# HGRN2 layer: per-token self scores moved from PE transposes to a Vector block transpose, partial sums and one small matmul, with scratch buffers shared

A Trainium2 kernel in raw Bass, reviewed for correctness before it was run.

## The reference

~~~python
import jax, jax.numpy as jnp
from jax import lax
import numpy as np
D_MODEL = 1024
BATCH = 1
SEQ = 1024
DEPTH = 2
N_MIXERS = 2
RMS_EPS = 1e-6
SB_HEADS = 8
SB_HEAD_DIM = D_MODEL // SB_HEADS
SB_WIDTH = SB_HEADS * SB_HEAD_DIM
Q_BLOCK = 128
HG_HEAD_K = 128
HG_HEADS = D_MODEL // HG_HEAD_K
HG_HEAD_V = D_MODEL // HG_HEADS
HG_KEY_WIDTH = HG_HEADS * HG_HEAD_K
HG_VALUE_WIDTH = HG_HEADS * HG_HEAD_V
CHUNK = 64
kernel_name = "hybrid_stickbreaking_hgrn2_trunk"
def rms_norm(x, gain):
    xf = x.astype(jnp.float32)
    y = xf * lax.rsqrt(jnp.mean(xf * xf, axis=-1, keepdims=True) + RMS_EPS)
    return (y * gain.astype(jnp.float32)).astype(x.dtype)
def split_heads(t, n_heads):
    b, s, _ = t.shape
    return t.reshape(b, s, n_heads, -1).transpose(0, 2, 1, 3)
def merge_heads(t):
    b, h, s, d = t.shape
    return t.transpose(0, 2, 1, 3).reshape(b, s, h * d)
def stick_breaking_attention(q, k, v):
    seq = q.shape[2]
    scale = q.shape[-1] ** -0.5
    outs = []
    for blk in range(seq // Q_BLOCK):
        start = blk * Q_BLOCK
        end = start + Q_BLOCK
        qb = q[:, :, start:end]
        kb = k[:, :, :end]
        vb = v[:, :, :end]
        z = jnp.einsum('bhtd,bhsd->bhts', qb, kb).astype(jnp.float32) * scale
        t_idx = start + jnp.arange(Q_BLOCK)[:, None]
        s_idx = jnp.arange(end)[None, :]
        causal = s_idx < t_idx
        log_beta = jax.nn.log_sigmoid(z)
        log_skip_j = jnp.where(causal, jax.nn.log_sigmoid(-z), 0.0)
        log_skip = lax.cumsum(log_skip_j, axis=3, reverse=True) - log_skip_j
        weights = jnp.where(causal, jnp.exp(log_beta + log_skip), 0.0)
        outs.append(jnp.einsum('bhts,bhsd->bhtd', weights.astype(vb.dtype), vb))
    return jnp.concatenate(outs, axis=2)
def hgrn2_chunkwise(q, log_f, k, i):
    b, h, s, dk = q.shape
    dv = i.shape[-1]
    n = s // CHUNK
    def to_chunks(a):
        return a.astype(jnp.float32).reshape(b, h, n, CHUNK, a.shape[-1]).transpose(2, 0, 1, 3, 4)
    qc, gc, kc, ic = to_chunks(q), to_chunks(log_f), to_chunks(k), to_chunks(i)
    incl = jnp.tril(jnp.ones((CHUNK, CHUNK), dtype=bool))[None, None, :, :, None]
    def step(state, xs):
        qb, gb, kb, ib = xs
        g_cum = jnp.cumsum(gb, axis=2)
        rel = g_cum[:, :, :, None, :] - g_cum[:, :, None, :, :]
        decay = jnp.exp(jnp.where(incl, rel, -jnp.inf))
        scores = jnp.einsum('bhtd,bhsd,bhtsd->bhts', qb, kb, decay)
        o_intra = jnp.einsum('bhts,bhsv->bhtv', scores, ib)
        o_inter = jnp.einsum('bhtd,bhdv->bhtv', qb * jnp.exp(g_cum), state)
        g_last = g_cum[:, :, -1:, :]
        new_state = (jnp.exp(g_last[:, :, 0, :])[..., None] * state
                     + jnp.einsum('bhsd,bhsv->bhdv', kb * jnp.exp(g_last - g_cum), ib))
        return new_state, o_intra + o_inter
    state0 = jnp.zeros((b, h, dk, dv), jnp.float32)
    _, oc = lax.scan(step, state0, (qc, gc, kc, ic))
    return oc.transpose(1, 2, 0, 3, 4).reshape(b, h, s, dv).astype(i.dtype)
def stick_breaking_layer(h, norm_gain, w_in, q_gain, k_gain, w_out):
    u = rms_norm(h, norm_gain)
    proj = u @ w_in
    q, k, v, gate = jnp.split(proj, 4, axis=-1)
    q = rms_norm(split_heads(q, SB_HEADS), q_gain)
    k = rms_norm(split_heads(k, SB_HEADS), k_gain)
    v = split_heads(v, SB_HEADS)
    o = merge_heads(stick_breaking_attention(q, k, v))
    return (o * jax.nn.silu(gate)) @ w_out
def hgrn2_layer(h, norm_gain, w_in, o_gain, w_out, lower_bound):
    u = rms_norm(h, norm_gain)
    proj = u @ w_in
    q, f_pre, i, gate = jnp.split(
        proj, [HG_KEY_WIDTH, 2 * HG_KEY_WIDTH, 2 * HG_KEY_WIDTH + HG_VALUE_WIDTH], axis=-1)
    q = split_heads(jax.nn.silu(q), HG_HEADS)
    f_pre = split_heads(f_pre, HG_HEADS).astype(jnp.float32)
    lb = lower_bound.astype(jnp.float32).reshape(HG_HEADS, 1, HG_HEAD_K)
    log_f = jnp.logaddexp(jnp.log(lb), jnp.log1p(-lb) + jax.nn.log_sigmoid(f_pre))
    k_in = -jnp.expm1(log_f)
    o = hgrn2_chunkwise(q, log_f, k_in, split_heads(i, HG_HEADS))
    o = merge_heads(rms_norm(o, o_gain))
    return (o * jax.nn.silu(gate)) @ w_out
def setup_inputs(seed: int = 0) -> dict:
    key = jax.random.key(seed)
    ks = jax.random.split(key, 12)
    n_a = (DEPTH + 1) // 2
    n_b = DEPTH // 2
    def normal(k, shape, scale):
        return jax.random.normal(k, shape, jnp.float32) * scale
    return {
        "x": normal(ks[0], (BATCH, SEQ, D_MODEL), 1.0),
        "sb_norm": 1.0 + normal(ks[1], (n_a, D_MODEL), 0.02),
        "sb_w_in": normal(ks[2], (n_a, D_MODEL, 4 * SB_WIDTH), D_MODEL ** -0.5),
        "sb_q_gain": 1.0 + normal(ks[3], (n_a, SB_HEAD_DIM), 0.02),
        "sb_k_gain": 1.0 + normal(ks[4], (n_a, SB_HEAD_DIM), 0.02),
        "sb_w_out": normal(ks[5], (n_a, SB_WIDTH, D_MODEL), SB_WIDTH ** -0.5),
        "hg_norm": 1.0 + normal(ks[6], (n_b, D_MODEL), 0.02),
        "hg_w_in": normal(ks[7], (n_b, D_MODEL, 2 * HG_KEY_WIDTH + 2 * HG_VALUE_WIDTH), D_MODEL ** -0.5),
        "hg_o_gain": 1.0 + normal(ks[8], (n_b, HG_HEAD_V), 0.02),
        "hg_w_out": normal(ks[9], (n_b, HG_VALUE_WIDTH, D_MODEL), HG_VALUE_WIDTH ** -0.5),
        "hg_lb_logits": normal(ks[10], (DEPTH, HG_KEY_WIDTH), 0.1),
    }
def reference(x, sb_norm, sb_w_in, sb_q_gain, sb_k_gain, sb_w_out,
              hg_norm, hg_w_in, hg_o_gain, hg_w_out, hg_lb_logits):
    lb_p = jax.nn.softmax(hg_lb_logits.astype(jnp.float32), axis=0)
    lb_table = jnp.cumsum(lb_p, axis=0) - lb_p[0]
    h = x
    for layer in range(DEPTH):
        j = layer // N_MIXERS
        if layer % N_MIXERS == 0:
            h = h + stick_breaking_layer(h, sb_norm[j], sb_w_in[j], sb_q_gain[j],
                                         sb_k_gain[j], sb_w_out[j])
        else:
            h = h + hgrn2_layer(h, hg_norm[j], hg_w_in[j], hg_o_gain[j], hg_w_out[j],
                                lb_table[layer])
    return h
_drawn_inputs = setup_inputs
def setup_inputs(seed=0):
    import zlib
    import numpy as np
    out = dict(_drawn_inputs(seed))
    spreads = {}
    factors = {'sb_norm': 4.118,
     'sb_q_gain': 8.0,
     'sb_k_gain': 8.0,
     'hg_norm': 3.879,
     'hg_o_gain': 5.51,
     'hg_lb_logits': 8.0}
    for name, (base, spread) in spreads.items():
        noise = np.random.default_rng([zlib.crc32(name.encode()), seed]).standard_normal(out[name].shape)
        drawn = base * np.exp(spread * noise) if base else spread * noise
        out[name] = __import__('jax').numpy.asarray(drawn.astype(out[name].dtype))
    for name, factor in factors.items():
        out[name] = (out[name] * factor).astype(out[name].dtype)
    return out
~~~

## The kernel before

This version passed the check below.

Parts that the change does not touch are left out, as marked.

~~~python
from contextlib import ExitStack
import concourse.bass as bass
from concourse import mybir
ALU = mybir.AluOpType
ACT = mybir.ActivationFunctionType
AX = mybir.AxisListType
F32 = mybir.dt.float32
F32R = mybir.dt.float32r
I32 = mybir.dt.int32
P = 128
D_MODEL = 1024
SEQ = 1024
KT = D_MODEL // P
TILES = SEQ // P
HEADS = D_MODEL // P
HALF = 512
RMS_EPS = 1e-6
LEVELS = [1, 2, 4, 8, 16, 32, 64]
MIRRORED_FROM = TILES // 2
def matmul_exact(pe, out, w_hi, w_lo, m_hi, m_lo, start, stop):
    pe.matmul(out, w_hi, m_hi, start=start, stop=False, skip_group_check=True)
    pe.matmul(out, w_hi, m_lo, start=False, stop=False, skip_group_check=True)
    return pe.matmul(out, w_lo, m_hi, start=False, stop=stop, skip_group_check=True)
def build_trunk(nc, x, sb_norm, sb_w_in, sb_q_gain, sb_k_gain, sb_w_out,
# ... lines 25 to 27 left out
    mixed = nc.dram_tensor("mixed_scratch", (2, HEADS, P, SEQ), F32).ap()
    h1 = nc.dram_tensor("h1_scratch", (SEQ, D_MODEL), F32).ap()
    w_out_hi = nc.dram_tensor("w_out_hi_scratch", (2, D_MODEL, D_MODEL), F32).ap()
    w_out_lo = nc.dram_tensor("w_out_lo_scratch", (2, D_MODEL, D_MODEL), F32).ap()
    with ExitStack() as ctx:
        def sb(name, shape, dt=F32, into=ctx):
            return into.enter_context(nc.sbuf_tensor(name, shape, dt))
# ... lines 35 to 51 left out
        def link(tag):
            def sem(name):
                return ctx.enter_context(nc.semaphore(f"{tag}_{name}"))
# ... lines 55 to 69 left out
        p_proj = [ctx.enter_context(nc.psum_tensor(f"p_proj{i}", [P, 4, P], F32)) for i in range(2)]
        p_pair = [ctx.enter_context(nc.psum_tensor(f"p_pair{i}", [P, 4, P], F32)) for i in range(2)]
        hg_w = {name: [ctx.enter_context(nc.semaphore(f"g_{name}{i}")) for i in range(4)]
                for name in ("w_loaded", "w_hi_ready", "w_ready")}
        hg_w["proj_done"] = ctx.enter_context(nc.semaphore("g_proj_done"))
        with ExitStack() as first_layer:
# ... lines 76 to 87 left out
            next_hi = ctx.enter_context(nc.sbuf_tensor("next_hi", [P, KT, SEQ], F32R, side="right"))
            next_lo = ctx.enter_context(nc.sbuf_tensor("next_lo", [P, KT, SEQ], F32R, side="right"))
            w_qf_hi = ctx.enter_context(nc.sbuf_tensor("w_qf_hi", [P, KT, 2, P], F32R, side="right"))
            w_qf_lo = ctx.enter_context(nc.sbuf_tensor("w_qf_lo", [P, KT, 2, P], F32R, side="right"))
# ... lines 92 to 105 left out
EARLY = HEADS - 2
# ... lines 107 to 222 left out
def build_attention(nc, c, small_inputs, x, gain, stage, m_in, link, w_in, w_out, ut_hi, ut_lo,
                    w_qkv_hi, w_qkv_lo, w_gate_hi, w_gate_lo, parts, p_proj, p_pair, mixed):
    Z_UNITS = [1, 1, 1, 1, 2, 2, 2, 2]
    ENDS = [sum(Z_UNITS[:i + 1]) for i in range(TILES)]
    UNITS = ENDS[-1]
    NAT, GATE = TILES, 2
# ... lines 229 to 232 left out
    USES = NAT + GATE
    PAIRS = TILES // 2
    FIRST = {"before": {}, "after": {}}
    PLAIN = {"before": {i: [("scores", 0, i)] for i in range(TILES)},
             "after": {i: ([("outputs", 0, (i - 3) // 2)] if i >= 3 and i % 2 == 1 else []) +
                       ([("turn", 0, i - 1)] if 1 <= i <= TILES else []) for i in range(USES)}}
    SQUEEZED = {"before": {0: [("scores", 0, 0), ("scores", 0, 1)],
# ... lines 240 to 257 left out
    LAST = {"before": {0: [("scores", 0, 7), ("row", 0, 0), ("row", 0, 1), ("outputs", 0, 2), ("mixed", 0, 2),
# ... lines 259 to 263 left out
    IN_ORDER = [("qkv", i) for i in range(NAT)] + [("gate", half) for half in range(GATE)]
    GATE_EARLY = IN_ORDER[:6] + [("gate", 0), ("qkv", 6), ("qkv", 7), ("gate", 1)]
    SPLIT_AT = [5, 6, 7, 9]
    with ExitStack() as ctx:
        def sb(name, shape, dt=F32):
            return ctx.enter_context(nc.sbuf_tensor("a_" + name, shape, dt))
        def psum(name, shape):
            return ctx.enter_context(nc.psum_tensor("a_" + name, shape, F32))
        def sem(name):
            return ctx.enter_context(nc.semaphore("a_" + name))
# ... lines 274 to 589 left out
        def _(dve):
# ... lines 591 to 622 left out
            def weigh(h, i):
# ... lines 624 to 628 left out
                dve.tensor_tensor_scan(chain, chain, diagonal[:, SEQ - width:SEQ + 1][:, ::-1], 0.0, ALU.mult,
                                       ALU.add).then_inc(scan_done, 1)
                dve.wait_ge(scan_done, TILES * h + i + 1)
                dve.tensor_tensor(beta[i % 2][:, 0:width], beta[i % 2][:, 0:width],
                                  skip[i % 2][:, 1:width + 1], ALU.mult).then_inc(weights_ready, 1)
            def attend(h, b, plan, when, i):
                for what, d, tile in plan[when].get(i, []):
# ... lines 636 to 662 left out
            def gate_outputs(h, b, g):
# ... lines 664 to 666 left out
                dve.tensor_tensor(gated[b][:, cols], gated[b][:, cols],
                                  p_o[:, :, :].rearrange("p a b -> p (a b)"),
                                  ALU.mult).then_inc(o_gated, 1)
            def finish_gate(n, nb, i, t):
                cols = slice(t * HALF, (t + 1) * HALF)
                dve.wait_ge(gate_sigmoid, GATE * n + t + 1)
                dve.tensor_tensor(gated[nb][:, cols], gated[nb][:, cols], p_wide[i % 2],
                                  ALU.mult).then_inc(gate_ready, 1)
            def step(h, b, plan, projects):
                n, nb = h + 1, 1 - b
                for i in range(USES):
# ... lines 678 to 681 left out
                    if known_first(n) and i == 1:
                        dve.wait_ge(qk_gains_loaded, 16 * 2)
                        dve.scalar_tensor_tensor(out=c["qk_gain"][:, :], in0=c["q_gain"][:, :],
                                                 scalar=float(P) ** 0.5, in1=c["k_gain"][:, :],
                                                 op0=ALU.mult, op1=ALU.mult).then_inc(dve_made, 1)
                    if known_first(n) and i == NAT:
                        dve.wait_ge(small_loaded, 16 * 3)
# ... lines 689 to 693 left out
                    if projects and i >= 3 and i % 2 == 1:
# ... lines 695 to 702 left out
                        dve.scalar_tensor_tensor(out=kt_lo[nb][:, cols],
                                                 in0=bank[:, 2:4, :].rearrange("p a b -> p (a b)"),
                                                 scalar=c["qk_gain"][:, 0:1], in1=kt_hi[nb][:, cols].bitcast(F32),
                                                 op0=ALU.mult, op1=ALU.subtract).then_inc(qk_ready, 1)
                    kind, t = projection(plan, i)
                    if projects and kind == "qkv":
# ... lines 709 to 744 left out
        def _(pool):
            def rms_of_x(i):
                pool.wait_ge(x_sum_ready, i + 1)
                pool.tensor_scalar(x_mean_sq[i % 2][:, :], x_sum_sq[i % 2][:, :], 1.0 / D_MODEL, RMS_EPS,
                                   ALU.mult, ALU.add).then_inc(x_mean_ready, 1)
                pool.wait_ge(x_mean_ready, i + 1)
                if i >= 2:
# ... lines 752 to 754 left out
            pool.memset(c["minus_half"][:, :], -0.5).then_inc(pool_made, 1)
            pool.memset(c["ident"][:, :], 0.0).then_inc(pool_made, 1)
            pool.wait_ge(pool_made, 2)
            pool.affine_select(out=c["ident"][:, :], in_=c["ident"][:, :], compare_op=ALU.not_equal, fill=1.0,
# ... lines 759 to 762 left out
            for i in range(2):
                pool.memset(skip[i][:, SEQ:SEQ + 1], 1.0).then_inc(pool_made, 1)
            pool.memset(diagonal[:, :], 0.0).then_inc(pool_made, 1)
            rms_of_x(1)
            def step(h, b, plan, projects):
# ... lines 768 to 770 left out
                for i in range(NAT):
                    if known_first(n) and i + 2 < TILES:
                        rms_of_x(i + 2)
                    if known_first(n) and i == NAT - 1:
                        pool.wait_ge(pool_made, 7)
                        pool.tensor_copy(diagonal[:, SEQ - P:SEQ], c["ident"][:, :]).then_inc(pool_made, 1)
                    rms = inv_rms[nb][i]
                    pool.wait_ge(sums_ready, 2 * (NAT * n + i) + 2)
                    if i >= 2 or not known_first(n):
                        pool.wait_ge(rms_ready, NAT * n + i - 1)
                    pool.tensor_tensor(mean_sq[i % 2][:, :], sum_sq[i % 2][:, :], c["head_eps"][:, 0:2],
                                       ALU.add).then_inc(mean_ready, 1)
                    pool.wait_ge(mean_ready, NAT * n + i + 1)
                    if not (isinstance(n, int) and n < 2):
# ... lines 785 to 787 left out
                    pool.wait_ge(k_ready, 2 * (NAT * n + i) + 1)
                    pool.tensor_tensor(rms[:, 2:3], rms[:, 0:1], c["minus_one"][:, :], ALU.mult).then_inc(rms_ready, 1)
                    pool.wait_ge(raw_ready, NAT * n + i + 1)
                    if i >= 4 or not known_first(n):
                        pool.wait_ge(qk_turned, PAIRS * n + (i - 4) // 2 + 1)
                    pool.tensor_tensor(k_scaled[i % 4][:, :], raw[i % 4][:, 1, :], rms[:, 1:2].to_broadcast([P, P]),
                                       ALU.mult).then_inc(k_ready, 1)
            heads(pool, step)
        @block.tensor
# ... lines 797 to 948 left out
def build_output_projection(nc, tag, c, stage, m_in, link, mixed, w_hi, w_lo, residual, dst,
# ... lines 950 to 955 left out
    with ExitStack() as ctx:
        def sb(name, shape, dt=F32):
            return ctx.enter_context(nc.sbuf_tensor(f"{tag}_{name}", shape, dt))
        def sem(name):
            return ctx.enter_context(nc.semaphore(f"{tag}_{name}"))
# ... lines 961 to 963 left out
        if gain is not None:
# ... lines 965 to 970 left out
            turned = [ctx.enter_context(nc.psum_tensor(f"{tag}_turned{i}", [P, 4, P], F32)) for i in range(2)]
# ... lines 972 to 1054 left out
        def _(dve):
# ... lines 1056 to 1061 left out
            def add_residual(i):
                dve.wait_ge(r_loaded[i % 2], 16 * (i // 2 + 1))
                for half in range(2):
                    cols = slice(half * HALF, (half + 1) * HALF)
                    dve.wait_ge(y_done, 2 * i + half + 1)
                    dve.tensor_tensor(h_tile[i][:, cols], h_tile[i][:, cols],
                                      p_y[(2 * i + half) % 4], ALU.add).then_inc(h_ready, 1)
            add_residual(0)
            for i in range(TILES + 1):
# ... lines 1071 to 1081 left out
                if gain is not None and i < TILES:
# ... lines 1083 to 1088 left out
                    dve.scalar_tensor_tensor(out=normed[i % 2][:, :], in0=h_tile[i],
                                             scalar=inv_rms[i % 2][:, 0:1], in1=gain_rows[:, :],
                                             op0=ALU.mult, op1=ALU.mult).then_inc(normed_ready, 1)
                if gain is not None and i + 3 < TILES:
                    mixed_lo(i + 3)
# ... lines 1094 to 1102 left out
        def _(pool):
            if gain is None:
                return
            for i in range(TILES):
                pool.wait_ge(sum_ready, i + 1)
                pool.tensor_scalar(mean_sq[i % 2][:, :], sum_sq[i % 2][:, :], 1.0 / D_MODEL, RMS_EPS,
                                   ALU.mult, ALU.add).then_inc(mean_ready, 1)
                pool.wait_ge(mean_ready, i + 1)
                if i >= 2:
# ... lines 1112 to 1162 left out
                project_first_half(0, KT)
                project_first_half(1, KT)
def build_hgrn(nc, c, stage, m_in, link, w, w_in, w_out, ut_hi, ut_lo,
               w_qf_hi, w_qf_lo, w_ig_hi, w_ig_lo, parts, p_proj, p_pair, mixed, residual):
    L = len(LEVELS)
    MASKED = L - 1
    SPLIT_AT = [3, 4, 6, 7]
    HALVES = SEQ // 2
    USES = 8
    with ExitStack() as ctx:
        def sb(name, shape, dt=F32):
            return ctx.enter_context(nc.sbuf_tensor("g_" + name, shape, dt))
        def psum(name, shape):
            return ctx.enter_context(nc.psum_tensor("g_" + name, shape, F32))
        def sem(name):
            return ctx.enter_context(nc.semaphore("g_" + name))
        q = [sb(f"q{b}", [P, SEQ]) for b in range(2)]
        k = [sb(f"k{b}", [P, SEQ]) for b in range(2)]
        prefix = [sb(f"prefix{b}", [P, SEQ]) for b in range(2)]
# ... lines 1182 to 1184 left out
        q_right = [sb(f"q_right{i}", [P, HALVES]) for i in range(2)]
        k_left = [sb(f"k_left{i}", [P, HALVES]) for i in range(2)]
        score_rows = [sb(f"scores{b}", [P, SEQ]) for b in range(2)]
        level_mask = sb("level_mask", [P, MASKED, HALF])
        scores = [rows[:, :].rearrange("p (m t) -> p m t", m=TILES) for rows in score_rows]
        q_chunk = sb("q_chunk", [P, SEQ])
        k_chunk = sb("k_chunk", [P, SEQ])
        qk = sb("qk", [P, SEQ])
        self_score = sb("self_score", [P, TILES])
        k_turned = sb("k_turned", [P, TILES, P])
        state = sb("state", [P, TILES, P])
        o = sb("o", [P, TILES, P])
        squares = [sb(f"squares{i}", [P, P]) for i in range(2)]
        sum_sq = sb("sum_sq", [P, TILES])
        sum_eps = sb("sum_eps", [P, TILES])
        inv_rms = sb("inv_rms", [P, TILES])
        out_turned = sb("out_turned", [P, SEQ])
        waits_taken = sb("waits_taken", [P, 1])
        p_wide = [bank[:, :, :].rearrange("p a b -> p (a b)") for bank in p_proj]
        p_level = [psum(f"p_level{i}", [P, HALF]) for i in range(2)]
        p_misc = [psum(f"p_misc{i}", [P, 4, P]) for i in range(2)] + p_pair
        p_last = [bank[:, :].rearrange("p (a b) -> p a b", b=P) for bank in p_level]
# ... lines 1207 to 1254 left out
            return p_wide[i % 2]
        def projected(n, i):
            if known_first(n) and i < 4:
                return [1, 3, 2, 4][i]
            return USES * n + i + 1
        def known_first(h):
            return isinstance(h, int) and h <= 0
        def splits_rows(h):
            return not isinstance(h, int)
        block = ctx.enter_context(nc.Block())
        @block.sync
        def _(sp):
            def load_out(r):
                if r < KT - 1:
                    sp.wait_ge(link["rows_free"], r + 1)
                else:
                    sp.wait_ge(proj_done, USES * HEADS)
                load_w_out(sp, ut_hi, ut_lo, w_out, link, r)
            def load(h, p):
# ... lines 1274 to 1276 left out
            def store(h):
                sp.wait_ge(out_ready, 2 * h + 2)
                sp.dma_start(mixed[bass.ds(h, 1), :, :].rearrange("o p s -> p (o s)"),
                             out_turned[:, :]).then_inc(out_stored, 16)
# ... lines 1281 to 1305 left out
        def _(act):
# ... lines 1307 to 1335 left out
                act.activation(value[b][:, tiles, :], both[:, :, 0, :], ACT.Copy)
                act.activation(gate[b][:, tiles, :], both[:, :, 1, :], ACT.Sigmoid).then_inc(ig_copied, 1)
            def square_outputs(h):
                for m in range(TILES):
                    act.wait_ge(o_ready, TILES * h + m + 1)
                    if m >= 2 or not known_first(h):
                        act.wait_ge(sums_ready, TILES * h + m - 1)
                    if m == 0 and not known_first(h):
                        act.wait_ge(rms_ready, 2 * h - 1)
                    act.activation(squares[m % 2][:, :], o[:, m, :], ACT.Square,
                                   accum_out=sum_sq[:, m:m + 1]).then_inc(sums_ready, 1)
            def last_head_hi(u):
                act.wait_ge(o_turned, 2 * (HEADS - 1) + u + 1)
                act.activation(parts["last_hi"][:, 4 * u:4 * u + 4, :], in_tile_order(p_last[u], 4 * u), ACT.Copy,
                               scale=c["o_scale"][:, 0:1]).then_inc(link["last_hi_ready"], 1)
            def finish(h, b):
                copy_keys(h)
                place_last(h, b)
                split_mixed_hi(act, m_in, parts, link, 2)
                square_outputs(h)
                split_mixed_hi(act, m_in, parts, link, 3)
                for u in range(2):
                    last_head_hi(u)
            def step(h, b, mixes, projects):
                if not projects:
                    finish(h, b)
# ... lines 1362 to 1365 left out
                for i in range(USES):
# ... lines 1367 to 1384 left out
                    elif projects:
                        act.wait_ge(proj_done, projected(n, i))
                        cols = slice((i % 2) * HALF, (i % 2 + 1) * HALF)
                        if i == 0 and not early:
                            act.wait_ge(state_ready, (TILES - 1) * (n - 1))
                            act.wait_ge(o_gated, n - 1)
                            act.wait_ge(chunk_ready, n - 1)
                        if i < 2:
                            act.activation(q[nb][:, cols], wide(n, i), ACT.Sigmoid).then_inc(q_sigmoid, 1)
# ... lines 1394 to 1401 left out
                    if mixes and i == 7:
                        for u in range(2):
                            act.wait_ge(o_turned, 2 * h + u + 1)
                            if u == 0 and not known_first(h):
                                act.wait_ge(out_stored, 16 * h)
                            act.activation(out_turned[:, u * HALF:(u + 1) * HALF].rearrange("p (a b) -> p a b", b=P),
                                           in_tile_order(p_misc[2 + u], 4 * u), ACT.Copy,
                                           scale=c["o_scale"][:, 0:1]).then_inc(out_ready, 1)
                    if splits_rows(h) and i in SPLIT_AT:
                        split_half_hi(act, m_in, link, h - 1, SPLIT_AT.index(i))
            heads(act, step)
        @block.vector
        def _(dve):
# ... lines 1415 to 1421 left out
            def prepare(h, b, level):
                half = LEVELS[level]
                pre, suf = prefix[b], suffix
                if level == 0:
# ... lines 1426 to 1429 left out
                    else:
                        dve.wait_ge(chunk_ready, h)
                else:
                    dve.wait_ge(doubled, 2 * (L * h + level) - 1)
# ... lines 1434 to 1442 left out
                else:
                    dve.tensor_tensor(k_out, k_in, lefts(suf, half), ALU.mult).then_inc(prepared, 1)
                    dve.wait_ge(doubled, 2 * (L * h + level))
                dve.tensor_tensor(q_out, rights(q[b], half), rights(pre, half),
                                  ALU.mult).then_inc(prepared, 1)
                dve.wait_ge(prepared, 2 * (L * h + level) + 1)
                if level == 0:
                    dve.tensor_copy(lefts(suf, half), rights(pre, half))
                    dve.memset(rights(suf, half), 1.0).then_inc(doubled, 1)
                else:
                    dve.tensor_tensor(lefts(suf, half), lefts(suf, half), right_ends(pre, half),
                                      ALU.mult).then_inc(doubled, 1)
                dve.wait_ge(prepared, 2 * (L * h + level) + 2)
                dve.wait_ge(doubled, 2 * (L * h + level) + 1)
                dve.tensor_tensor(rights(pre, half), rights(pre, half), left_ends(pre, half),
                                  ALU.mult).then_inc(doubled, 1)
            def place(h, b, level):
                half = LEVELS[level]
# ... lines 1461 to 1468 left out
                mask = level_mask[:, level, :].bitcast(I32).rearrange("p (e b r) -> p e b r", e=2, r=half)
                dve.copy_predicated(rights(score_rows[b], half), mask,
                                    bank[:, :].rearrange("p (e b r) -> p e b r", e=2, r=half)
                                    ).then_inc(level_placed, 1)
            def chunk_keys(h, b):
                dve.wait_ge(doubled, 2 * L * (h + 1))
                if not known_first(h):
                    dve.wait_ge(o_done, 2 * h)
                    dve.wait_ge(k_turned_done, 2 * h)
                    dve.wait_ge(self_done, 2 * h)
                dve.tensor_tensor(k_chunk[:, :], k[b][:, :], suffix[:, :], ALU.mult).then_inc(k_chunk_ready, 1)
            def chunk_queries(h, b):
                dve.tensor_tensor(qk[:, :], q[b][:, :], k[b][:, :], ALU.mult)
                dve.tensor_tensor(q_chunk[:, :], q[b][:, :], prefix[b][:, :], ALU.mult).then_inc(chunk_ready, 1)
            def states(h, b, banks):
                for m in range(TILES - 1):
                    bank = banks[m // 4][:, m % 4, :]
                    dve.wait_ge(update_done, 2 * h + m // 4 + 1)
                    if m == 0:
                        if not known_first(h):
                            dve.wait_ge(o_done, 2 * h)
                        dve.tensor_copy(state[:, 1, :], bank).then_inc(state_ready, 1)
                    else:
                        dve.wait_ge(state_ready, (TILES - 1) * h + m)
                        dve.scalar_tensor_tensor(out=state[:, m + 1, :], in0=state[:, m, :],
                                                 scalar=prefix[b][:, tile_end(m):tile_end(m) + 1], in1=bank,
                                                 op0=ALU.mult, op1=ALU.add).then_inc(state_ready, 1)
            def outputs(h, b):
                dve.wait_ge(self_ready, 2 * h + 2)
                if not known_first(h):
                    dve.wait_ge(o_turned, 2 * h)
                for m in range(TILES):
                    dve.wait_ge(o_done, 2 * h + m // 4 + 1)
                    dve.scalar_tensor_tensor(out=o[:, m, :], in0=value[b][:, m, :], scalar=self_score[:, m:m + 1],
                                             in1=p_misc[m // 4][:, m % 4, :], op0=ALU.mult,
                                             op1=ALU.add).then_inc(o_ready, 1)
            def finish_gates(h, b, i):
                dve.wait_ge(ig_copied, 4 * h + i - 3)
                tiles = slice(2 * (i - 4), 2 * (i - 4) + 2)
                both = p_wide[i % 2][:, :].rearrange("p (t a v) -> p t a v", t=2, a=2)
                dve.tensor_tensor(gate[b][:, tiles, :], gate[b][:, tiles, :], both[:, :, 1, :],
                                  ALU.mult).then_inc(gate_ready, 1)
            def gate_outputs(h, b):
                dve.wait_ge(rms_ready, 2 * h + 2)
                dve.wait_ge(gate_ready, 4 * h + 4)
                for m in range(TILES):
                    ins = dve.scalar_tensor_tensor(out=o[:, m, :], in0=o[:, m, :], scalar=inv_rms[:, m:m + 1],
                                                   in1=gate[b][:, m, :], op0=ALU.mult, op1=ALU.mult)
                ins.then_inc(o_gated, 1)
            def sum_self_scores(h, banks):
                if not known_first(h):
                    dve.wait_ge(o_ready, TILES * h)
                for u in range(2):
                    dve.wait_ge(self_done, 2 * h + u + 1)
                    dve.tensor_reduce(self_score[:, 4 * u:4 * u + 4], banks[u][:, :, :], AX.X,
                                      ALU.add).then_inc(self_ready, 1)
            def last_head_lo(u):
                dve.wait_ge(link["last_hi_ready"], u + 1)
                dve.scalar_tensor_tensor(out=parts["last_lo"][:, 4 * u:4 * u + 4, :],
                                         in0=in_tile_order(p_last[u], 4 * u), scalar=c["o_scale"][:, 0:1],
                                         in1=parts["last_hi"][:, 4 * u:4 * u + 4, :].bitcast(F32),
                                         op0=ALU.mult, op1=ALU.subtract).then_inc(link["last_ready"], 1)
            def finish(h, b):
                prepare(h, b, 5)
                prepare(h, b, 6)
                chunk_keys(h, b)
                place(h, b, 4)
                place(h, b, 5)
                chunk_queries(h, b)
                sum_self_scores(h, p_misc)
                states(h, b, p_last)
                split_mixed_lo(dve, m_in, parts, link, 2)
                outputs(h, b)
                gate_outputs(h, b)
                split_mixed_lo(dve, m_in, parts, link, 3)
                for u in range(2):
                    last_head_lo(u)
            def step(h, b, mixes, projects):
                if not projects:
                    finish(h, b)
                    return
                n, nb = h + 1, 1 - b
                last_head = isinstance(n, int) and n == HEADS - 1
                for i in range(USES):
                    if mixes and projects and i < 3:
                        prepare(h, b, 4 + i)
                        place(h, b, 3 + i)
                    if mixes and projects and i == 3:
                        chunk_keys(h, b)
                        chunk_queries(h, b)
                    if mixes and i == 4:
                        sum_self_scores(h, p_misc[2:4])
                    if projects and not last_head and i >= 4:
                        prepare(n, nb, i - 4)
                    if last_head and i >= 4:
                        if i == 7:
                            place(n, nb, 2)
                        prepare(n, nb, {4: 0, 5: 1, 6: 3, 7: 4}[i])
                    if last_head and i in (4, 5):
                        split_mixed_lo(dve, m_in, parts, link, i - 4)
                    if mixes and i == 5:
                        states(h, b, p_misc[2:4])
                    if last_head and i == 5:
                        prepare(n, nb, 2)
                    if mixes and i == 6:
                        outputs(h, b)
                    if projects and not last_head and i >= 5:
                        place(n, nb, i - 5)
                    if last_head and i >= 5:
                        place(n, nb, {5: 0, 6: 1, 7: 3}[i])
                    if mixes and i == 7:
                        gate_outputs(h, b)
# ... lines 1581 to 1584 left out
                    if projects:
                        cols = slice((i % 2) * HALF, (i % 2 + 1) * HALF)
                        if i < 2:
                            dve.wait_ge(q_sigmoid, 2 * n + i + 1)
                            dve.tensor_tensor(q[nb][:, cols], q[nb][:, cols], wide(n, i),
                                              ALU.mult).then_inc(q_ready, 1)
                        elif i < 4:
                            dve.wait_ge(f_sigmoid, 2 * n + i - 1)
# ... lines 1593 to 1595 left out
                            dve.tensor_scalar(k[nb][:, cols], k[nb][:, cols], scale, None,
                                              ALU.mult).then_inc(fk_ready, 1)
                        elif not last_head or i < 6:
                            finish_gates(n, nb, i)
                        elif i == 7:
                            for use in (6, 7):
                                finish_gates(n, nb, use)
                    if splits_rows(h) and i in SPLIT_AT:
                        split_half_lo(dve, m_in, link, h - 1, SPLIT_AT.index(i))
            heads(dve, step)
        @block.gpsimd
        def _(pool):
            pool.memset(tile_masks(0, 1), 1.0).then_inc(masks_made, 1)
            pool.wait_ge(masks_made, 1)
            for n, half in enumerate(LEVELS[:MASKED]):
                for e in range(2):
                    mask = level_mask[:, n, e * HALF // 2:e * HALF // 2 + P // 2]
                    mask = mask.rearrange("p (b r) -> p b r", r=half)
                    pool.affine_select(out=mask, in_=mask, compare_op=ALU.is_ge, fill=0.0, base=-e * half,
# ... lines 1615 to 1620 left out
            for i in range(2):
                pool.memset(score_rows[i][:, :], 0.0).then_inc(masks_made, 1)
            def step(h, b, mixes, projects):
                if not mixes:
                    return
                pool.wait_ge(sums_ready, TILES * h + TILES)
                if not known_first(h):
                    pool.wait_ge(rms_ready, 2 * h)
                pool.tensor_tensor(sum_eps[:, :], sum_sq[:, :], c["head_eps"][:, :], ALU.add).then_inc(rms_ready, 1)
                pool.wait_ge(rms_ready, 2 * h + 1)
                if not known_first(h):
# ... lines 1632 to 1635 left out
        def _(pe):
# ... lines 1637 to 1651 left out
                pe.wait_ge(k_chunk_ready, h + 1)
                if not known_first(h):
                    pe.wait_ge(o_ready, TILES * h)
                for u in range(2):
                    for m in range(4 - u):
                        last = pe.transpose(p_misc[u][:, m, :],
                                            k_chunk[:, (4 * u + m) * P:(4 * u + m + 1) * P],
                                            c["ident"][:, :])
                    last.then_inc(k_turned_done, 1)
            def turn_self_products(h, banks):
                pe.wait_ge(chunk_ready, h + 1)
                for u in range(2):
                    for m in range(4):
                        last = pe.transpose(banks[u][:, m, :], qk[:, (4 * u + m) * P:(4 * u + m + 1) * P],
                                            c["ident"][:, :])
                    last.then_inc(self_done, 1)
            def update(h, b, banks):
                for u in range(2):
                    pe.wait_ge(k_turned_ready, 2 * h + u + 1)
                    for m in range(4 * u, min(4 * u + 4, TILES - 1)):
                        last = pe.matmul(banks[u][:, m % 4, :], k_turned[:, m, :], value[b][:, m, :],
                                         start=True, stop=True)
                    last.then_inc(update_done, 1)
            def mix_values(h, b):
                pe.wait_ge(last_placed, h + 1)
                for u in range(2):
                    for m in range(4 * u, 4 * u + 4):
                        dst = p_misc[u][:, m % 4, :]
                        last = pe.matmul(dst, scores[b][:, m, :], value[b][:, m, :], start=True,
                                         stop=(m == 0))
                        if m > 0:
                            pe.wait_ge(state_ready, (TILES - 1) * h + m)
                            last = pe.matmul(dst, q_chunk[:, m * P:(m + 1) * P], state[:, m, :],
                                             start=False, stop=True)
                    last.then_inc(o_done, 1)
            def turn_outputs(h, banks):
                pe.wait_ge(o_gated, h + 1)
                for u in range(2):
                    pe.wait_ge(state_ready, (TILES - 1) * (h + 1))
                    for m in range(4):
                        last = pe.transpose(banks[u][:, m, :], o[:, 4 * u + m, :], c["ident"][:, :])
                    last.then_inc(o_turned, 1)
            def last_tiles(i):
                def partial(tile, kt):
# ... lines 1696 to 1721 left out
            def finish(h, b):
                pe.wait_ge(gate_ready, 4 * HEADS)
                rows((0,), 0)
                pe.wait_ge(out_ready, 2 * h)
                rows((1,), 0)
                multiply_level(h, 5)
                rows((0, 1), 1)
                turn_keys(h)
                multiply_level(h, 6)
                rows((0,), 2)
                pe.wait_ge(level_placed, MASKED * HEADS)
                pe.wait_ge(last_placed, HEADS)
                pe.wait_ge(k_turned_ready, 2 * HEADS)
                turn_self_products(h, p_misc)
                update(h, b, p_last)
                rows((1,), 2)
                pe.wait_ge(self_ready, 2 * HEADS)
                mix_values(h, b)
                rows((0, 1), 3)
                rows((0, 1), 4)
                rows((0, 1), 5)
                turn_outputs(h, p_last)
                rows((0, 1), 6)
            def step(h, b, mixes, projects):
                if not projects:
                    finish(h, b)
                    return
                n, nb = h + 1, 1 - b
                last_head = isinstance(n, int) and n == HEADS - 1
                for i in range(USES):
# ... lines 1752 to 1786 left out
                                                        w_ig_hi[:, kt, :, :].rearrange("p a b -> p (a b)"),
                                                        w_ig_lo[:, kt, :, :].rearrange("p a b -> p (a b)"),
                                                        kt == 0, kt == KT - 1)
                        if not (last_head and i >= 6):
                            last.then_inc(proj_done, 1)
                    if mixes and projects and i < 3:
                        multiply_level(h, 4 + i)
                    if mixes and i == 3:
                        turn_keys(h)
                        if not known_first(h):
                            pe.wait_ge(out_ready, 2 * h)
                        turn_self_products(h, p_misc[2:4])
                    if projects and not last_head and i >= 4:
                        multiply_level(n, i - 4)
                    if last_head:
                        for level in {4: [0], 5: [1], 6: [2, 3], 7: [4]}.get(i, []):
                            multiply_level(n, level)
                    if mixes and i == 4:
                        pe.wait_ge(self_ready, 2 * h + 2)
                        update(h, b, p_misc[2:4])
                    if mixes and i == 5:
                        mix_values(h, b)
                    if mixes and i == 7:
                        turn_outputs(h, p_misc[2:4])
            for h in range(-1, HEADS):
                step(h, h % 2, h >= 0, h < HEADS - 1)
_INS = ["x", "sb_norm", "sb_w_in", "sb_q_gain", "sb_k_gain", "sb_w_out",
        "hg_norm", "hg_w_in", "hg_o_gain", "hg_w_out", "hg_lb_logits"]
def kernel(**inputs):
    import numpy as _np
# ... lines 1817 to 1821 left out
    for name in _INS:
        a = _np.ascontiguousarray(inputs[name])
        arrays[f"in_{name}_dram"] = a
        args.append(nc.dram_tensor(f"in_{name}_dram", a.shape, _mybir.dt.from_np(a.dtype), kind="ExternalInput").ap())
    result = nc.dram_tensor("out_0_dram", inputs["x"].shape, _mybir.dt.float32, kind="ExternalOutput").ap()
# ... lines 1827 to 1830 left out
~~~

## The change

The self score of each token, the sum over the key dimension of `q * k`, used to cost eight PE transposes per head and two reductions out of PSUM. Now the Vector engine transposes `qk` in 32x32 blocks into `o`, reduces each block row to 32 partial sums, and one matmul with `same_row` adds the four partition blocks. A `same_block` mask then picks each partition's own column into `self_score`. The scratch for `squares` moves into `k_turned`, and the sums use the slot of the update bank that `update` leaves free.

~~~diff
--- before.py
+++ after.py
@@ -1168,8 +1168,10 @@
     MASKED = L - 1
     SPLIT_AT = [3, 4, 6, 7]
     HALVES = SEQ // 2
     USES = 8
+    BLOCK = 32
+    PARTIALS = SEQ // BLOCK
     with ExitStack() as ctx:
         def sb(name, shape, dt=F32):
             return ctx.enter_context(nc.sbuf_tensor("g_" + name, shape, dt))
         def psum(name, shape):
@@ -1190,12 +1192,14 @@
         q_chunk = sb("q_chunk", [P, SEQ])
         k_chunk = sb("k_chunk", [P, SEQ])
         qk = sb("qk", [P, SEQ])
         self_score = sb("self_score", [P, TILES])
+        same_row = sb("same_row", [P, P])
+        same_block = sb("same_block", [P, P // BLOCK])
         k_turned = sb("k_turned", [P, TILES, P])
         state = sb("state", [P, TILES, P])
         o = sb("o", [P, TILES, P])
-        squares = [sb(f"squares{i}", [P, P]) for i in range(2)]
+        squares = [k_turned[:, i, :] for i in range(2)]
         sum_sq = sb("sum_sq", [P, TILES])
         sum_eps = sb("sum_eps", [P, TILES])
         inv_rms = sb("inv_rms", [P, TILES])
         out_turned = sb("out_turned", [P, SEQ])
@@ -1260,8 +1264,10 @@
         def known_first(h):
             return isinstance(h, int) and h <= 0
         def splits_rows(h):
             return not isinstance(h, int)
+        def self_steps(h, steps):
+            return 4 * h + steps + 2
         block = ctx.enter_context(nc.Block())
         @block.sync
         def _(sp):
             def load_out(r):
@@ -1341,9 +1347,9 @@
                     if m >= 2 or not known_first(h):
                         act.wait_ge(sums_ready, TILES * h + m - 1)
                     if m == 0 and not known_first(h):
                         act.wait_ge(rms_ready, 2 * h - 1)
-                    act.activation(squares[m % 2][:, :], o[:, m, :], ACT.Square,
+                    act.activation(squares[m % 2], o[:, m, :], ACT.Square,
                                    accum_out=sum_sq[:, m:m + 1]).then_inc(sums_ready, 1)
             def last_head_hi(u):
                 act.wait_ge(o_turned, 2 * (HEADS - 1) + u + 1)
                 act.activation(parts["last_hi"][:, 4 * u:4 * u + 4, :], in_tile_order(p_last[u], 4 * u), ACT.Copy,
@@ -1474,9 +1480,9 @@
                 dve.wait_ge(doubled, 2 * L * (h + 1))
                 if not known_first(h):
                     dve.wait_ge(o_done, 2 * h)
                     dve.wait_ge(k_turned_done, 2 * h)
-                    dve.wait_ge(self_done, 2 * h)
+                    dve.wait_ge(self_done, h)
                 dve.tensor_tensor(k_chunk[:, :], k[b][:, :], suffix[:, :], ALU.mult).then_inc(k_chunk_ready, 1)
             def chunk_queries(h, b):
                 dve.tensor_tensor(qk[:, :], q[b][:, :], k[b][:, :], ALU.mult)
                 dve.tensor_tensor(q_chunk[:, :], q[b][:, :], prefix[b][:, :], ALU.mult).then_inc(chunk_ready, 1)
@@ -1493,11 +1499,9 @@
                         dve.scalar_tensor_tensor(out=state[:, m + 1, :], in0=state[:, m, :],
                                                  scalar=prefix[b][:, tile_end(m):tile_end(m) + 1], in1=bank,
                                                  op0=ALU.mult, op1=ALU.add).then_inc(state_ready, 1)
             def outputs(h, b):
-                dve.wait_ge(self_ready, 2 * h + 2)
-                if not known_first(h):
-                    dve.wait_ge(o_turned, 2 * h)
+                dve.wait_ge(self_ready, self_steps(h, 4))
                 for m in range(TILES):
                     dve.wait_ge(o_done, 2 * h + m // 4 + 1)
                     dve.scalar_tensor_tensor(out=o[:, m, :], in0=value[b][:, m, :], scalar=self_score[:, m:m + 1],
                                              in1=p_misc[m // 4][:, m % 4, :], op0=ALU.mult,
@@ -1514,15 +1518,26 @@
                 for m in range(TILES):
                     ins = dve.scalar_tensor_tensor(out=o[:, m, :], in0=o[:, m, :], scalar=inv_rms[:, m:m + 1],
                                                    in1=gate[b][:, m, :], op0=ALU.mult, op1=ALU.mult)
                 ins.then_inc(o_gated, 1)
-            def sum_self_scores(h, banks):
+            def fold_self_products(h):
+                dve.wait_ge(chunk_ready, h + 1)
+                if not known_first(h):
+                    dve.wait_ge(o_turned, 2 * h)
+                dve.transpose(flat(o), qk[:, :]).then_inc(self_ready, 1)
+                dve.wait_ge(self_ready, self_steps(h, 1))
+                dve.tensor_reduce(qk[:, :PARTIALS], flat(o).rearrange("p (n i) -> p n i", i=BLOCK), AX.X,
+                                  ALU.add).then_inc(self_ready, 1)
+            def pick_self_scores(h, banks):
+                picked = qk[:, PARTIALS:2 * PARTIALS].rearrange("p (m n) -> p m n", m=TILES)
+                sums = banks[1][:, 3, :PARTIALS].rearrange("p (m n) -> p m n", m=TILES)
+                dve.wait_ge(self_done, h + 1)
+                dve.tensor_tensor(picked, sums, same_block[:, :].unsqueeze(1).broadcast_to([P, TILES, P // BLOCK]),
+                                  ALU.mult).then_inc(self_ready, 1)
+                dve.wait_ge(self_ready, self_steps(h, 3))
                 if not known_first(h):
                     dve.wait_ge(o_ready, TILES * h)
-                for u in range(2):
-                    dve.wait_ge(self_done, 2 * h + u + 1)
-                    dve.tensor_reduce(self_score[:, 4 * u:4 * u + 4], banks[u][:, :, :], AX.X,
-                                      ALU.add).then_inc(self_ready, 1)
+                dve.tensor_reduce(self_score[:, :], picked, AX.X, ALU.add).then_inc(self_ready, 1)
             def last_head_lo(u):
                 dve.wait_ge(link["last_hi_ready"], u + 1)
                 dve.scalar_tensor_tensor(out=parts["last_lo"][:, 4 * u:4 * u + 4, :],
                                          in0=in_tile_order(p_last[u], 4 * u), scalar=c["o_scale"][:, 0:1],
@@ -1534,11 +1549,12 @@
                 chunk_keys(h, b)
                 place(h, b, 4)
                 place(h, b, 5)
                 chunk_queries(h, b)
-                sum_self_scores(h, p_misc)
                 states(h, b, p_last)
+                fold_self_products(h)
                 split_mixed_lo(dve, m_in, parts, link, 2)
+                pick_self_scores(h, p_last)
                 outputs(h, b)
                 gate_outputs(h, b)
                 split_mixed_lo(dve, m_in, parts, link, 3)
                 for u in range(2):
@@ -1555,10 +1571,9 @@
                         place(h, b, 3 + i)
                     if mixes and projects and i == 3:
                         chunk_keys(h, b)
                         chunk_queries(h, b)
-                    if mixes and i == 4:
-                        sum_self_scores(h, p_misc[2:4])
+                        fold_self_products(h)
                     if projects and not last_head and i >= 4:
                         prepare(n, nb, i - 4)
                     if last_head and i >= 4:
                         if i == 7:
@@ -1567,8 +1582,9 @@
                     if last_head and i in (4, 5):
                         split_mixed_lo(dve, m_in, parts, link, i - 4)
                     if mixes and i == 5:
                         states(h, b, p_misc[2:4])
+                        pick_self_scores(h, p_misc[2:4])
                     if last_head and i == 5:
                         prepare(n, nb, 2)
                     if mixes and i == 6:
                         outputs(h, b)
@@ -1601,8 +1617,13 @@
                             for use in (6, 7):
                                 finish_gates(n, nb, use)
                     if splits_rows(h) and i in SPLIT_AT:
                         split_half_lo(dve, m_in, link, h - 1, SPLIT_AT.index(i))
+            by_block = c["ident"][:, :].rearrange("p (n j) -> p n j", j=BLOCK)
+            dve.tensor_reduce(same_row[:, :].rearrange("p (n j) -> p n j", j=BLOCK),
+                              by_block.rearrange("p n j -> p j n").unsqueeze(1).broadcast_to(
+                                  [P, P // BLOCK, BLOCK, P // BLOCK]), AX.X, ALU.add).then_inc(self_ready, 1)
+            dve.tensor_reduce(same_block[:, :], by_block, AX.X, ALU.add).then_inc(self_ready, 1)
             heads(dve, step)
         @block.gpsimd
         def _(pool):
             pool.memset(tile_masks(0, 1), 1.0).then_inc(masks_made, 1)
@@ -1657,15 +1678,11 @@
                         last = pe.transpose(p_misc[u][:, m, :],
                                             k_chunk[:, (4 * u + m) * P:(4 * u + m + 1) * P],
                                             c["ident"][:, :])
                     last.then_inc(k_turned_done, 1)
-            def turn_self_products(h, banks):
-                pe.wait_ge(chunk_ready, h + 1)
-                for u in range(2):
-                    for m in range(4):
-                        last = pe.transpose(banks[u][:, m, :], qk[:, (4 * u + m) * P:(4 * u + m + 1) * P],
-                                            c["ident"][:, :])
-                    last.then_inc(self_done, 1)
+            def sum_self_products(h, banks):
+                pe.wait_ge(self_ready, self_steps(h, 2))
+                pe.matmul(banks[1][:, 3, :PARTIALS], same_row[:, :], qk[:, :PARTIALS], start=True, stop=True).then_inc(self_done, 1)
             def update(h, b, banks):
                 for u in range(2):
                     pe.wait_ge(k_turned_ready, 2 * h + u + 1)
                     for m in range(4 * u, min(4 * u + 4, TILES - 1)):
@@ -1673,8 +1690,9 @@
                                          start=True, stop=True)
                     last.then_inc(update_done, 1)
             def mix_values(h, b):
                 pe.wait_ge(last_placed, h + 1)
+                pe.wait_ge(chunk_ready, h + 1)
                 for u in range(2):
                     for m in range(4 * u, 4 * u + 4):
                         dst = p_misc[u][:, m % 4, :]
                         last = pe.matmul(dst, scores[b][:, m, :], value[b][:, m, :], start=True,
@@ -1731,13 +1749,12 @@
                 rows((0,), 2)
                 pe.wait_ge(level_placed, MASKED * HEADS)
                 pe.wait_ge(last_placed, HEADS)
                 pe.wait_ge(k_turned_ready, 2 * HEADS)
-                turn_self_products(h, p_misc)
                 update(h, b, p_last)
                 rows((1,), 2)
-                pe.wait_ge(self_ready, 2 * HEADS)
                 mix_values(h, b)
+                sum_self_products(h, p_last)
                 rows((0, 1), 3)
                 rows((0, 1), 4)
                 rows((0, 1), 5)
                 turn_outputs(h, p_last)
@@ -1792,19 +1809,18 @@
                     if mixes and projects and i < 3:
                         multiply_level(h, 4 + i)
                     if mixes and i == 3:
                         turn_keys(h)
-                        if not known_first(h):
-                            pe.wait_ge(out_ready, 2 * h)
-                        turn_self_products(h, p_misc[2:4])
                     if projects and not last_head and i >= 4:
                         multiply_level(n, i - 4)
                     if last_head:
                         for level in {4: [0], 5: [1], 6: [2, 3], 7: [4]}.get(i, []):
                             multiply_level(n, level)
                     if mixes and i == 4:
-                        pe.wait_ge(self_ready, 2 * h + 2)
+                        if not known_first(h):
+                            pe.wait_ge(out_ready, 2 * h)
                         update(h, b, p_misc[2:4])
+                        sum_self_products(h, p_misc[2:4])
                     if mixes and i == 5:
                         mix_values(h, b)
                     if mixes and i == 7:
                         turn_outputs(h, p_misc[2:4])
~~~

## The check

The check is the build for the chip, then a run in the instruction-level simulator with its race detector on. The run must end, and the outputs must be finite and agree with the reference within bounds. The ways it can end:

A. it passes
B. a data race: two accesses to the same memory (SBUF, PSUM or DRAM) that nothing orders, a PSUM bank conflict among them
C. a semaphore race: a wait that different increments can meet, or an increment or clear that is not ordered with a wait and can change what the wait sees
D. deadlock or hang: instructions wait on each other for ever, whether the build finds the cycle, the simulator stops, or the run times out
E. NaN or inf turns up in an output or on the way
F. wrong values: finite, but they differ from the reference by more than the check allows
G. a read of memory that was never written or still holds another tile's data, or an access out of bounds
H. the build refuses the kernel: no space, an operand or instruction that the hardware rules do not allow, or a check of the builder such as low-precision accumulation
I. the chip stops the program with an error

## The review, before the run

**Arithmetic.** The block transpose gives `o[32a+i, 32n+j] = qk[32a+j, 32n+i]`, and the reduce over j leaves a partial sum at `[32a+i, n]`.
- `same_row[p, m]` is 1 where p and m agree modulo 32, so the matmul yields the full score of token 32n+i on every partition 32b+i.
- `self_score[p, m]` needs n = 4m + p//32, which is what `same_block` selects. This is correct.
- All operands are fp32, and the masked values are finite.

**`self_ready`.** There are two increments before `heads`, then four per head, all from DVE in order. `self_steps(h, s) = 4h + s + 2` matches each one. For head 0 the transpose makes 3, the partials 4, the pick 5 and the scores 6.

**`self_done`.** There is one increment per head, and the waits are `h` and `h + 1`. They match.

**`o` as scratch.** The fold waits `o_turned, 2 * h`, so PE has finished reading head h-1. ACT's reads precede that through `sums_ready`, `rms_ready` and `o_gated`. The wait dropped from `outputs` is covered by the fold.

**`squares` in `k_turned`.** PE's `update` reads `k_turned`. DVE's `states` waits for both `update_done` counts before `outputs` raises `o_ready`, which ACT needs before writing squares. The next `copy_keys` depends on a later `turn_keys`. Safe.

**`qk`.** Partials are overwritten by the next head only after `self_done, h`. The picked columns are ordered by DVE's own waits. `mix_values` regained the `chunk_ready` wait that `turn_self_products` used to supply.

**Deadlock.** PE's new wait at i == 4 needs only the DVE fold at i == 3. The pick at i == 5 needs only PE's i == 4 work. In `finish`, the fold follows `states`, which needs `update`, and PE issues `update` earlier. No cycle is visible.

**Space and operands.** Two `[P, P]` buffers go; one `[P, P]` and one `[P, 4]` come. The pick has one PSUM input. `flat` is defined outside the shown lines, and the fp32 block transpose on DVE is a new instruction here. Both carry a little build risk.

**PSUM bank of the new sum.** This place deserves the least trust. In `step`, PE runs

`update(h, b, p_misc[2:4])`
`sum_self_products(h, p_misc[2:4])`

`update` fills slots 0 to 2 of `banks[1]` for m = 4..6, and the m = 6 matmul raises `update_done` to 2h+2. The sum then writes `banks[1][:, 3, :PARTIALS]`, in the same 2 KiB bank and on all four quadrants.

DVE's `states` reads `banks[1]` for m = 4, 5, 6 after `dve.wait_ge(update_done, 2 * h + m // 4 + 1)`. That count is raised before the sum matmul. DVE waits for `self_done` only afterwards, in `pick_self_scores`.

In the other direction, PE waits `self_steps(h, 2)`. The fold at i == 3 raises that count, before `states` at i == 5. So neither side waits for the other. The columns are disjoint, but the bank and quadrants are shared.

The Trainium skill's PSUM page says that a TensorE write against a VectorE read of one bank and quadrant collides even at different columns, and that guards must go by bank.

Overlap in time is plausible. Four dependent copies from `banks[0]` take about a microsecond, close to the three fp32 update matmuls of u = 1. DVE can therefore reach m = 4 just as the sum runs.

`finish` does not have this hole. There the sum follows `mix_values`, which waits for every `state_ready`, and its fold also follows `states`. The earlier code kept `update` and the self products apart with `pe.wait_ge(self_ready, 2 * h + 2)`, which this change removes.

A detector working only on bytes would see disjoint columns and let the kernel pass. One that works by bank should stop at the first mixed head.

A 0.30, B 0.57, C 0.01, D 0.03, E 0.01, F 0.03, G 0.01, H 0.03, I 0.01

Forecast: B

## The result

The version failed with a data race.

~~~text
PsumBankConflict: PSUM bank conflict (core 0): DVE READ(p_pair1) and the earlier PE WRITE(p_pair1) both use PSUM bank 3, partitions 0-31, and nothing orders them: the earlier instruction is PE instruction #4123 and engine DVE is only synchronized with PE instructions through #4122. Two engines may not access one 2048-byte PSUM bank within the same 32-partition quadrant at the same time, reads included and whether or not their bytes overlap (here partitions 0-127 on PE and 0-127 on DVE): the bank is one single-ported RAM per partition and the hardware does not arbitrate. On trn2 the NEFF runs to completion and NRT reports TRAINIUM_NC_ERROR_TYPE_PSUM_COLLISION (NRT_EXEC_COMPLETED_WITH_ERR, code 1004), a colliding read can return corrupted data and a colliding Activation or DVE write is mostly dropped; measured for every pairing of a PE write, an Activation read or write and a DVE read or write in one block, clean across quadrants and across banks. Order the two with a semaphore wait, or put them on different banks. (neuron-cc's scheduler fences such pairs, in a pass concourse does not run; Tile serializes the accesses to each PSUM bank.)
Prior Instruction I-11345 :  PE Matmult wait:S[g_self_ready]>=4 out=[dt.float32@p_pair1_set+384:[[512, 128], [1, 32]]] in=[dt.float32@g_qk_set:[[1024, 128], [1, 32]], dt.float32@g_same_row_set:[[128, 128], [1, 128]]] start_tensor_calc=True stop_tensor_calc=True tile_size=(128, 128) tile_position=(0, 0)  update:S[g_self_done]++1
Current Instruction I-9490 : DVE TensorScalarPtr wait:S[g_state_ready]>=4 out=[dt.float32@g_state_set+640:[[1024, 128], [1, 128]]] in=[dt.float32@g_state_set+512:[[1024, 128], [1, 128]], dt.float32@g_prefix0_set+512:[[1024, 128], [1, 1]], dt.float32@p_pair1_set:[[512, 128], [1, 128]]] op0=AluOpType.mult reverse0=False op1=AluOpType.add reverse1=False apply_transpose=False is_tensor_scalar_addr=False is_scalar_tensor_tensor=True is_tensor_tensor_scan=False negate_second_output=False  update:S[g_state_ready]++1
~~~

## The repair

A later version passed the same check. Against the failing version:

~~~diff
--- before.py
+++ after.py
@@ -1812,20 +1812,20 @@
                         turn_keys(h)
                     if projects and not last_head and i >= 4:
                         multiply_level(n, i - 4)
                     if last_head:
                         for level in {4: [0], 5: [1], 6: [2, 3], 7: [4]}.get(i, []):
                             multiply_level(n, level)
                     if mixes and i == 4:
                         if not known_first(h):
                             pe.wait_ge(out_ready, 2 * h)
+                        sum_self_products(h, p_misc[2:4])
                         update(h, b, p_misc[2:4])
-                        sum_self_products(h, p_misc[2:4])
                     if mixes and i == 5:
                         mix_values(h, b)
                     if mixes and i == 7:
                         turn_outputs(h, p_misc[2:4])
             for h in range(-1, HEADS):
                 step(h, h % 2, h >= 0, h < HEADS - 1)
 _INS = ["x", "sb_norm", "sb_w_in", "sb_q_gain", "sb_k_gain", "sb_w_out",
         "hg_norm", "hg_w_in", "hg_o_gain", "hg_w_out", "hg_lb_logits"]
 def kernel(**inputs):
~~~

## Why

**The two accesses.** The message ties to one trip by counting. The PE matmul waits `S[g_self_ready]>=4`, and `self_steps(0, 2)` is 4*0 + 2 + 2 = 4, so it is `sum_self_products` of head 0. The DVE instruction waits `S[g_state_ready]>=4`, which is `(TILES - 1) * h + m` with h = 0 and m = 4. It writes `g_state_set+640`, which is `state[:, 5, :]`. It is therefore the m = 4 trip of `states` in head 0.

**One bank.** `p_misc` ends with `p_pair`, so `banks[1]` of `p_misc[2:4]` is `p_pair1`. The PE writes columns 384 to 415 of it (`banks[1][:, 3, :PARTIALS]`). The DVE reads columns 0 to 127 (`banks[1][:, 0, :]`). The columns are disjoint, but the bank and all four quadrants are the same.

**The missing order.** In the failing version PE runs these two lines:

`update(h, b, p_misc[2:4])`
`sum_self_products(h, p_misc[2:4])`

The last matmul of `update` (m = 6) raises `update_done` to 2h+2, and the sum follows it. From PE, DVE's read at m = 4 needs only `update_done` at `2 * h + m // 4 + 1`, which is 2 for head 0, so it may start before the sum is done. DVE first waits for this head's `self_done` in `pick_self_scores`, after `states`.

PE's wait for `self_ready` is met by the fold at i == 3, before `states` at i == 5, so it does not hold the sum back until those reads are done either. The message agrees: the sum is `#4123`, and DVE is synchronized with PE only through `#4122`. That `#4122` is the m = 6 matmul is an inference from the code order.

**Why the earlier version was clean here.** PE waited `pe.wait_ge(self_ready, 2 * h + 2)` before `update`, so DVE had finished reading the self products. In the lines shown, the next PE write to either bank after its signal was in `turn_outputs`, which waits for `o_gated` and for all of the head's `state_ready`. The change put one write behind the signal with no wait for DVE's reads.

**The repair.** It only moves `sum_self_products(h, p_misc[2:4])` above `update(h, b, p_misc[2:4])`. According to the PSUM page of the Trainium skill, "PSUM — Partial Sum Buffer", matmuls complete in program order. So `update_done` at 2h+2 now also says that the sum has landed, and the wait DVE already had covers it.

This is a real ordering and not a way to quiet the checker. The `out_ready` wait stays above both calls, so ACT's read of the previous head's turned outputs is still ordered before the sum's write. The sum needs only the fold at i == 3 and the previous head's `out_ready`, so no cycle arises. `update` writes slots 0 to 2 of `banks[1]` with `start=True, stop=True`, which leaves the data in slot 3 of that bank alone.

**Lines with nothing to do with it.** The repaired version keeps `squares` in `k_turned`, the block transpose into `o`, `same_row`, `same_block`, the removed `o_turned` wait in `outputs`, and the order in `finish`, and it passed. In `finish` the sum follows `mix_values`, whose m = 7 trip waits for `state_ready` 7h+7, so every read of `states` is over.

**Not settled.** The message shows a missing order, not by how much the two accesses overlap in time. The run stopped at head 0. By the PE loop, heads 1 to 6 take the same lines, but no run shows them.

## On a chip

It can do harm on a chip: the Trainium skill's page "PSUM — Partial Sum Buffer" reports that a TensorE write meeting a VectorE read in one bank and quadrant raises `PSUM_COLLISION` (status 1004) even at disjoint columns, and that the colliding read mostly gets wrong data. Here that read feeds `state[:, m + 1, :]`, so a bad value would carry into the later tiles of the head. Whether the two would meet in time on a chip is not shown; no chip run is given.

## The review in hindsight

The review forecast B and named the place, the engines and the first head that the message reports. The deciding step was to ask which PE instruction the DVE wait really covers: "That count is raised before the sum matmul. DVE waits for `self_done` only afterwards, in `pick_self_scores`." It then checked the other direction, through `self_steps(h, 2)`, and compared with `finish`, where the order holds.

One argument was unnecessary and loosely put. "Four dependent copies from `banks[0]` take about a microsecond" gives no source for its figure. Only the m = 0 trip is a `tensor_copy`; the next three are `scalar_tensor_tensor`. The message turns on the absence of an order ("nothing orders them"), so no estimate of timing was needed.

The 0.30 left on A came from doubt whether the detector works by bytes or by bank. The tool counts the bank and quadrant "whether or not their bytes overlap".

## What to carry to other kernels

When a small result is placed in a free slot of a PSUM bank, check every other engine's access to that bank and its quadrants, not just to the slot's columns. For each semaphore that releases a bank to a reader, confirm that no later PE write to the same bank follows the signalling matmul without a wait for that reader to finish, unless another wait that the reader passes before its read covers that write too; a wait on something earlier, as here, does not count. If a write can move ahead of the signalling matmul, program order on PE lets the reader's existing wait cover it, but its order after earlier accesses to the bank, and whether the matmuls behind it spare its columns, must still be checked. Replacing a step that carried a wait calls for asking again what that wait kept apart.
